# A change to a kernel

A Trainium2 kernel in raw Bass. Each change is traced through the code before it is run; then its result is given, and at the end why.

## The inputs

From the reference program:

~~~python
D_MODEL = 1024
BATCH = 1
SEQ = 256
DEPTH = 2
N_META = 16
RWKV_HEAD_DIM = 64
RWKV_WIDTH = D_MODEL // 4
RWKV_HEADS = RWKV_WIDTH // RWKV_HEAD_DIM
DECAY_LORA = 32
AAA_LORA = 32
GATE_LORA = 64
DIFF_QK_DIM = 64
DIFF_V_DIM = 2 * DIFF_QK_DIM
DIFF_WIDTH = D_MODEL // 2
DIFF_HEADS = DIFF_WIDTH // DIFF_V_DIM
CONV_WIDTH = D_MODEL - RWKV_WIDTH - DIFF_WIDTH
CONV_K = 3
ROPE_THETA = 500000.0
ROPE_DIM = DIFF_QK_DIM // 4
Q_BLOCK = 128
D_FF = 2816
N_EXPERTS = 8
TOP_K = 2
MOE_BLOCK = 256
N_DENSE = (DEPTH + 1) // 2
N_MOE = DEPTH // 2
NORM_EPS = 1e-6
RWKV_GN_EPS = 64e-5
SUBLN_EPS = 1e-5
NEG_INF = -1e30
RWKV_COLS = 3 * RWKV_WIDTH + DECAY_LORA + AAA_LORA + GATE_LORA
DIFF_COLS = 2 * DIFF_HEADS * 2 * DIFF_QK_DIM + DIFF_HEADS * DIFF_V_DIM
CONV_COLS = 3 * CONV_WIDTH
IN_COLS = RWKV_COLS + DIFF_COLS + CONV_COLS
kernel_name = "hymba_rwkv7_diffattn_shortconv_moe"
~~~

The reference program's inputs, by name, type and shape:

~~~text
x: float32 [1, 256, 1024]
meta_tokens: float32 [16, 1024]
mix_norm_g: float32 [2, 1024]
w_in: float32 [2, 1024, 3200]
tm_mu: float32 [2, 896]
tm_w0: float32 [2, 256]
tm_w_decay_up: float32 [2, 32, 256]
tm_a0: float32 [2, 256]
tm_w_a_up: float32 [2, 32, 256]
tm_w_g_up: float32 [2, 64, 256]
tm_k_k: float32 [2, 256]
tm_k_a: float32 [2, 256]
tm_r_k: float32 [2, 4, 64]
tm_gn_g: float32 [2, 256]
tm_gn_b: float32 [2, 256]
da_q_norm_g: float32 [2, 64]
da_k_norm_g: float32 [2, 64]
da_lambda_q1: float32 [2, 64]
da_lambda_k1: float32 [2, 64]
da_lambda_q2: float32 [2, 64]
da_lambda_k2: float32 [2, 64]
da_subln_g: float32 [2, 128]
sc_conv_w: float32 [2, 3, 256]
w_out: float32 [2, 1024, 1024]
ffn_norm_g: float32 [2, 1024]
ffn_w_gate: float32 [1, 1024, 2816]
ffn_w_up: float32 [1, 1024, 2816]
ffn_w_down: float32 [1, 2816, 1024]
router_w: float32 [1, 1024, 8]
moe_w_gate: float32 [1, 8, 1024, 2816]
moe_w_up: float32 [1, 8, 1024, 2816]
moe_w_down: float32 [1, 8, 2816, 1024]
~~~

## The kernel

This version passes the check below. Parts that the changes do not touch are left out, as marked.

~~~python
import math
from collections import namedtuple
from contextlib import ExitStack
import numpy as np
import concourse.bass as bass
from concourse import mybir
F32 = mybir.dt.float32
F32R = mybir.dt.float32r
I32 = mybir.dt.int32
U32 = mybir.dt.uint32
ALU = mybir.AluOpType
ACT = mybir.ActivationFunctionType
AXX = mybir.AxisListType.X
P = 128
D = 1024
DC = D // P
SEQ = 256
# ... lines 18 to 22 left out
DEPTH = 2
# ... lines 24 to 28 left out
NE = 8
TOPK = 2
IN_COLS = 3200
NCH = IN_COLS // P
RWKV_CH, Q_CH, K_CH, V_CH, BG_CH, CG_CH, U_CH = 0, 7, 11, 15, 19, 21, 23
LAM_INIT = [0.8 - 0.6 * math.exp(-0.3 * i) for i in range(DEPTH)]
NORM_EPS, GN_EPS, SUB_EPS = 1e-6, 64e-5, 1e-5
CH = 32
NCHUNK = -(-T // CH)
E_HALF = math.exp(-0.5)
CAP = 96
MAXO = (SEQ * TOPK) // CAP
NIT = NE + MAXO + 1
# ... lines 42 to 47 stand in the diff
PIECE = 2 * P
ROWS = 48
(MIXG, FFNG, MU, W0, A0, KK, KA, RK, GNG, GNB, QG, KG, SUBG, CONV, LAMQ, LAMK) = (
    0, 8, 16, 23, 25, 27, 29, 31, 33, 35, 37, 38, 39, 40, 46, 47)
FIRSTS = (MIXG, FFNG, MU, W0, A0, KK, KA, RK, GNG, GNB, QG, KG, SUBG, CONV, LAMQ, LAMK, ROWS)
def column(l, k):
    g = max(i for i, first in enumerate(FIRSTS) if first <= k)
    return DEPTH * FIRSTS[g] + (FIRSTS[g + 1] - FIRSTS[g]) * l + k - FIRSTS[g]
CONSTS = ["ident", "ones", "blk", "rope", "m16t", "m16", "moff", "m32s", "m32i", "causal", "tri"]
WIDE = ["cos", "sin", "reset", "iota"]
def constants():
    r = np.arange(P)
    a, b = r[:, None], r[None, :]
    c = {
        "ident": a == b,
        "ones": np.ones((P, P)),
# ... lines 64 to 80 left out
    cos, sin = np.ones((P, T), np.float32), np.zeros((P, T), np.float32)
# ... lines 82 to 85 left out
    iota = np.broadcast_to(np.arange(CAP * -(-SEQ // CAP)), (P, CAP * -(-SEQ // CAP)))
    parts = [np.asarray(c[n], np.float32) for n in CONSTS] + [cos, sin, reset, iota]
    return np.ascontiguousarray(np.concatenate([np.asarray(x, np.float32) for x in parts], axis=1))
def build(nc, A, out):
    ctx = ExitStack()
    with ctx:
        def sb(name, shape, dt=F32):
            return ctx.enter_context(nc.sbuf_tensor(name, shape, dt))
        def sems(*names):
            return namedtuple("Semaphores", names)(*(ctx.enter_context(nc.semaphore(n)) for n in names))
        ps = ctx.enter_context(nc.psum_tensor("ps", [P, 8, 512], F32))
        hT = sb("hT", [P, DC, T])
        hnT = sb("hnT", [P, DC, T])
        ring_small = sb("ring_small", [P, SMALL_RING, SLOT])
# ... lines 100 to 102 left out
        wide = CAP * -(-SEQ // CAP)
        cst = sb("cst", [P, P * len(CONSTS) + 3 * T + wide])
        C = namedtuple("Tables", CONSTS)(*(cst[:, P * k:P * k + P] for k in range(len(CONSTS))))
        o = P * len(CONSTS)
        cosT, sinT, resetT = (cst[:, o + k * T:o + (k + 1) * T] for k in range(3))
        iotaT = cst[:, o + 3 * T:o + 3 * T + wide]
# ... lines 109 to 112 left out
        router = sb("router", [P, DC, NE])
        ARENA = 33216
        arena_at = nc.sbuf_base
        arena = sb("arena", [P, ARENA])
        used = [0]
        def carve(*shape):
            n = int(np.prod(shape))
            v = arena[:, used[0]:used[0] + n]
            used[0] += n
            assert used[0] <= ARENA, used[0]
            if len(shape) == 1:
                return v
            names = "abcd"[:len(shape)]
            return v.rearrange(f"p ({' '.join(names)}) -> p {' '.join(names)}",
                               **{n: s for n, s in zip(names, shape)})
        def carve_parts(name, *shape):
            o = -(-used[0] // 8) * 8
            used[0] = o
            carve(int(np.prod(shape)))
            return nc.alloc_sbuf_tensor_at(name, [P, *shape], F32R, offset=arena_at + 4 * o)
        projT = carve(NCH, T + 2)
        sqT = carve(DC, T)
        used[0] = o_at = -(-used[0] // 8) * 8
        oT = carve(DC, T)
        hxT = carve(7, T)
        lora = carve(T)
        lora_w = carve(RW)
        eT, cumT, PtT, AtT, KtT, KhT, aT, gT, kkT, bT, BtT, RtT, bonusT, kks = (carve(2, T) for _ in range(14))
        cvT = kks
        tok_at = used[0]
        tokAV = carve(3, 2, 256)
        tokBK = carve(2, 2, 256)
        mark = used[0]
        m16, mt16, moff, m2, mt2, ntm, qm = (carve(4, P) for _ in range(7))
        rbm, rkm = ([carve(4, P), carve(4, P), carve(4, TILES[2][1])] for _ in range(2))
        wT = carve(2, T)
        nv = carve(256)
        zTok = carve(3, 256)
        uTok = carve(3, 256)
        stT = carve(NCHUNK, 2, NR)
        pst = carve(2, NR)
# ... lines 154 to 160 left out
        used[0] = mark
        xTok = carve(3, D)
        used[0] = o_at
        xp_hi = carve_parts("xp_hi", DC, T)
        used[0] = tok_at
        xp_lo = carve_parts("xp_lo", DC, T)
        assert used[0] <= mark
        used[0] = mark
        wp_hi, wp_lo = carve_parts("wp_hi", IN_PARTS, SLOT), carve_parts("wp_lo", IN_PARTS, SLOT)
        used[0] = 0
        big = carve(BIG_RING - SMALL_RING, SLOT)
        w_hi = carve_parts("w_hi", PARTS, SLOT)
        mark = used[0]
        low_at = used[0] = ARENA - PARTS * SLOT
        w_lo = carve_parts("w_lo", PARTS, SLOT)
        used[0] = mark
        xd_hi, xd_lo = carve_parts("xd_hi", DC, T), carve_parts("xd_lo", DC, T)
        hd_hi, hd_lo = carve_parts("hd_hi", FC, T), carve_parts("hd_lo", FC, T)
        sgd = carve(2, 2, T)
        assert used[0] <= low_at
        hmd = sgd
        used[0] = mark
        xm_hi, xm_lo = carve_parts("xm_hi", DC, CAP), carve_parts("xm_lo", DC, CAP)
        hm_hi, hm_lo = carve_parts("hm_hi", FC, CAP), carve_parts("hm_lo", FC, CAP)
        y_hi, y_lo = carve_parts("y_hi", D), carve_parts("y_lo", D)
        ohT = carve_parts("ohT", SEQ)
        sgm = carve(2, PIECE)
        hmTok = carve(2, PIECE)
        hnTok = carve(NT, D)
        oneh = carve(NT, CAP)
        gsel = carve(NT, 1)
        gslot = carve(1)
        lgS, sel, posx, gates, oh1, oh2, top8 = (carve(NT, NE) for _ in range(7))
# ... lines 194 to 199 stand in the diff
        fsum = sb("fsum", [1, 2, NIT])
# ... lines 201 to 207 stand in the diff
        def rows_piece(w, r0):
            return w[r0:r0 + PIECE, :].rearrange("(c p) n -> p c n", p=P)
        def mixer_loads(l):
            for n0 in range(0, IN_COLS, PIECE):
                n = min(PIECE, IN_COLS - n0)
                yield cols_piece(w_in[l], n0, n), DC * n
            for n0 in range(0, D, PIECE):
                yield cols_piece(w_out[l], n0, PIECE), SLOT
        def ffn_loads(g, u, d):
            for s in range(FF // PIECE):
                yield cols_piece(g, s * PIECE, PIECE), SLOT
                yield cols_piece(u, s * PIECE, PIECE), SLOT
            for s in range(FF // PIECE):
# ... lines 221 to 227 stand in the diff
            if k < MIXN:
                s = k % SMALL_RING
            elif k < MIXN + FFNN:
                s = (k - MIXN + MIXN % SMALL_RING) % BIG_RING
            else:
                s = (k - STATIC + SMALL_RING) % SMALL_RING
            slot_of.append(s)
            prior.append(last[s])
# ... lines 236 to 245 stand in the diff
            "x_mm", "h_ready", "sq_ready", "nsum_mm", "root_ready", "kk_max", "rs_ready", "hn_ready",
            "proj_mm", "proj_act", "proj_dve",
            "shift_d", "hx_ready", "lora_act", "lora_sig", "lora_mm", "lora_out",
            "decay_ready", "exp_ready", "kk_sq", "kk_mm", "bonus_pre", "bonus_mm", "til_ready",
            "tok_mm", "tok_ready", "mat_mm", "mat_ev", "lvl_mm", "lvl_act", "lvl_dve", "q1_ready",
            "wt_mm", "wt_act", "nv_ready",
            "u_mm", "u_ready", "st_mm", "st_ready", "y_mm", "y_sb",
            "gn_mm", "gn_cent", "gn_sq", "gn_root", "gn_inv", "oa_ready", "oc_ready",
            "qk_sq", "qk_mm", "qg_ready", "qcos_ready", "rot_mm", "rot_read", "qk_ready",
            "vt_mm", "vt_ready", "lam_prod", "lam_mm", "lam_exp",
            "sc_mm", "mx_ready", "p_ready", "pd_ready", "pt_mm", "pt_ready", "o_mm", "o_sb", "osq_ready",
            "ob_mm", "ob_root", "ob_inv", "ob_ready", "wout_mm",
# ... lines 258 to 261 left out
            "hntok_mm", "hntok_ready", "lg_mm", "gap_ready", "gap_exp", "sel_ready", "pos_mm", "table_ready",
# ... lines 263 to 266 left out
        def freed(k):
            if MIXN <= k < MIXN + FFNN:
                return S.lo_ready, k - MIXN + 1
            l, q = (0, k) if k < MIXN else (1, k - MIXN - FFNN)
            n_in = -(-IN_COLS // PIECE)
            if q < n_in:
                return S.wp_lo_ready, n_in * l + q + 1
            return S.wout_mm, DC * l + 2 * (q - n_in) + 2
        block = ctx.enter_context(nc.Block())
        def vc(l, k, n=1):
            return vcol[:, column(l, k):column(l, k) + n]
        def bc(ap, n):
            return ap.unsqueeze(1).broadcast_to([ap.shape[0], n, ap.shape[1]])
        def tail(ap, n):
            return ap.unsqueeze(len(ap.shape)).broadcast_to(list(ap.shape) + [n])
# ... lines 282 to 311 left out
        def _(sp):
            sp.dma_start(cst[:], A["consts"]).then_inc(S.consts_in, 16)
            sp.dma_start(xTok[0:META, 0, :], A["meta_tokens"]).then_inc(S.x_in, 16)
            sp.dma_start(xTok[META:P, 0, :], A["x"][0, 0:P - META, :]).then_inc(S.x_in, 16)
            sp.dma_start(xTok[:, 1, :], A["x"][0, P - META:2 * P - META, :]).then_inc(S.x_in, 16)
            sp.dma_start(xTok[0:META, 2, :], A["x"][0, 2 * P - META:SEQ, :]).then_inc(S.x_in, 16)
            sp.wait_ge(S.params_act, 16 * len(tall))
            sp.wait_ge(S.params_pool, 16 * len(halves))
            k = 0
            for stage in (mixer_loads(0),
                          ffn_loads(A["ffn_w_gate"][0], A["ffn_w_up"][0], A["ffn_w_down"][0]),
                          mixer_loads(1)):
                for src, width in stage:
                    s = slot_of[k]
                    if prior[k] is not None:
                        sp.wait_ge(*freed(prior[k]))
                    if MIXN <= k < MIXN + FFNN and SMALL_RING <= s:
                        sp.wait_ge(S.h_ready, 2 * DC)
                    dst = slot(s)[:, 0:width].rearrange("p (c n) -> p c n", c=src.shape[1])
                    sp.dma_start(dst, src).then_inc(loaded[s], 16)
                    k += 1
            def item_loads(i, expert, first, end):
                pieces = list(ffn_loads(*(A[n][0, expert] for n in ("moe_w_gate", "moe_w_up", "moe_w_down"))))
                for j in range(first, end):
                    src = pieces[j][0]
# ... lines 337 to 346 stand in the diff
                item_loads(i, i, SMALL_RING, FFNN)
                item_loads(i + 1, i + 1, 0, PARTS)
            sp.wait_ge(S.table_ready, 1)
            n_items = sp.value_load(ntab[0:1, 0:1], min_val=NE, max_val=NE + MAXO)
            with sp.Fori(NE - 1, n_items) as i:
                expert = sp.value_load(tab[0:1, 0, bass.ds(i, 1)], min_val=0, max_val=NE - 1)
                item_loads(i, expert, PARTS, FFNN)
                expert = sp.value_load(tab[0:1, 0, bass.ds(i + 1, 1)], min_val=0, max_val=NE - 1)
                item_loads(i + 1, expert, 0, PARTS)
            for i, (t0, n) in enumerate(OUT_TILES):
                sp.wait_ge(S.out_act, i + 1)
                sp.wait_ge(S.out_dve, i + 1)
                sp.dma_start(out[0, t0 - META:t0 - META + n, :], hnTok[0:n, i, :]).then_inc(S.out_stored, 16)
            sp.wait_ge(S.out_stored, 16 * NT)
        @block.gpsimd
        def _(pool):
            done = [0]
            def step(ins):
                done[0] += 1
                ins.then_inc(S.pool_chain, 1)
                pool.wait_ge(S.pool_chain, done[0])
            def qk_cosine(l, k):
                pool.wait_ge(S.qg_ready, 8 * l + 4 * k + 4)
                pool.tensor_tensor(cur(Q_CH + 4 * k, 4), hnT[:, 4 * k:4 * k + 4, :], bc(cosT, 4),
                                   ALU.mult).then_inc(S.qcos_ready, 1)
            for first, half, src in halves:
                row = DEPTH * first
                pool.dma_start(vrow[row:row + DEPTH, 64 * half:64 * half + 64], src).then_inc(S.params_pool, 16)
            for k, eps in enumerate((NORM_EPS, GN_EPS, SUB_EPS)):
                pool.memset(epsT[:, k:k + 1], eps).then_inc(S.eps_set, 1)
            for l in range(DEPTH):
# ... lines 378 to 388 left out
                for j in range(3):
# ... lines 390 to 394 left out
                    if j:
                        step(pool.tensor_tensor(oT[:, 6:8, :], oT[:, 6:8, :], cvT, ALU.add))
# ... lines 397 to 399 left out
        def _(act):
            for first, src in tall:
                row = DEPTH * first
                act.dma_start(vrow[row:row + src.shape[0], :], src).then_inc(S.params_act, 16)
# ... lines 404 to 415 left out
            def inverse_root(dst, tmp, src, scale, eps, logged, done, k):
                bias = {} if eps is None else {"bias": epsT[:, eps:eps + 1]}
                act.activation(tmp, src, ACT.Ln, scale=scale, **bias).then_inc(logged, 1)
                act.wait_ge(logged, k)
                act.activation(dst, tmp, ACT.Exp, scale=-0.5).then_inc(done, 1)
# ... lines 421 to 426 left out
            def in_high(l, q):
                k, n = (MIXN + FFNN) * l + q, min(PIECE, IN_COLS - PIECE * q)
                act.wait_ge(loaded[slot_of[k]], 16 * load_value[k])
                if q >= IN_PARTS:
                    act.wait_ge(S.proj_mm, NCH * l + 2 * (q - IN_PARTS) + 2)
                act.activation(wp_hi[:, q % IN_PARTS, 0:DC * n], slot(slot_of[k])[:, 0:DC * n],
# ... lines 433 to 438 left out
            def rwkv_lora_out(l):
                act.wait_ge(S.vhalf_ready, DEPTH)
                for k, dst in ((0, eT), (1, aT)):
                    act.wait_ge(S.lora_mm, 3 * l + k + 1)
                    for p in range(2):
                        act.activation(dst[:, p, :], ps[:, 2 + 2 * k + p, 0:T], ACT.Tanh, scale=0.5,
# ... lines 445 to 453 left out
            def rwkv_tok(l):
                k = 0
                for i, (t0, n) in enumerate(TILES):
                    for bank, dst in ((4, tokAV), (5, tokBK))[:2 if i < 2 else 1]:
                        k += 1
                        act.wait_ge(S.tok_mm, 5 * l + k)
                        act.activation(dst[0:n, i], ps[0:n, bank, :].rearrange("p (a b) -> p a b", a=2),
                                       ACT.Copy).then_inc(S.tok_ready, 1)
            def rwkv_levels(l, i):
# ... lines 463 to 465 left out
                def copy(dst, bank, need):
                    act.wait_ge(S.lvl_mm, at + need)
                    act.activation(dst[0:n, :, 0:n], ps[0:n, bank, :].rearrange("p (h t) -> p h t", h=4)[:, :, 0:n],
# ... lines 469 to 554 left out
            def output(l, h):
                act.wait_ge(S.o_mm, 4 * l + h + 1)
                act.activation(oat[:, h, :], ps[:, 3, 0:T], ACT.Copy).then_inc(S.o_sb, 1)
                act.wait_ge(S.o_sb, 4 * l + h + 1)
                act.activation(sqT[:, h, :], oat[:, h, :], ACT.Square).then_inc(S.osq_ready, 1)
            def high(g, slot_no, value, parts):
                act.wait_ge(loaded[slot_no], value)
                if parts is not None:
                    act.wait_ge(S.parts_used, parts)
                act.activation(w_hi[:, g % PARTS, :], slot(slot_no), ACT.Copy).then_inc(S.hi_ready, 1)
            def dense_high(j):
# ... lines 566 to 573 stand in the diff
                if l:
                    act.wait_ge(S.h_ready, DC * (2 * l + 1))
                squares(2 * l)
                in_high(l, 0)
                norm_root(2 * l)
                act.dma_start(lora_w[0:32, :], A["tm_w_decay_up"][l]).then_inc(S.lora_w_in, 16)
                act.dma_start(lora_w[32:64, :], A["tm_w_a_up"][l]).then_inc(S.lora_w_in, 16)
                act.dma_start(lora_w[64:128, :], A["tm_w_g_up"][l]).then_inc(S.lora_w_in, 16)
                for c in range(DC):
                    act.wait_ge(S.hn_ready, 2 * DC * l + c + 1)
                    act.activation(xp_hi[:, c, :], hnT[:, c, :], ACT.Copy).then_inc(S.xp_hi_ready, 1)
# ... lines 585 to 606 left out
                if l == 0:
# ... lines 608 to 614 left out
                    for j in range(FFNN):
                        s = j // 2
                        if j % 2 and s < FC // 2:
# ... lines 618 to 621 left out
                            act.activation(sgd[:, s % 2], ps[:, b:b + 2, 0:T], ACT.Silu).then_inc(S.silu_ready, 1)
                        if j + PARTS < FFNN:
                            dense_high(j + PARTS)
# ... lines 625 to 640 left out
            for j in range(1, PARTS):
                item_high(0, j)
            def gathered_high(i):
                for half in range(2):
                    act.wait_ge(S.gather_mm, 2 * i + (half + 1))
                    act.activation(xm_hi[:, 4 * half:4 * half + 4, :],
                                   ps[:, 4 + half, 0:4 * CAP].rearrange("p (c t) -> p c t", c=4),
                                   ACT.Copy).then_inc(S.xm_hi_ready, 1)
            def slots_turned(i):
                act.wait_ge(S.oht_mm, i + 1)
# ... lines 651 to 659 stand in the diff
                    if j + PARTS < FFNN:
                        item_high(i, j + PARTS)
                    elif j < FFNN - 1:
                        item_high(i + 1, j + PARTS - FFNN)
                    if j % 2 and s < FC // 2:
                        act.wait_ge(S.parts_used, i * FFNN + (FFNN + j + 1))
                        if s >= 2:
                            act.wait_ge(S.mhid_prod, i * (FC // 2) + (s - 1))
                        act.activation(sgm[0:CAP, s % 2, :], ps[0:CAP, s % 2, 0:PIECE],
                                       ACT.Silu).then_inc(S.msilu_ready, 1)
                    if j % 2 and 1 <= s <= FC // 2:
                        act.wait_ge(S.ht_mm, i * (FC // 2) + s)
                        act.activation(hm_hi[:, 2 * s - 2:2 * s, :],
                                       ps[:, 4 + (s - 1) % 2, 0:2 * CAP].rearrange("p (c t) -> p c t", c=2),
                                       ACT.Copy).then_inc(S.hm_hi_ready, 1)
                act.wait_ge(S.parts_used, i * FFNN + 2 * FFNN)
                for z in range(2):
                    act.activation(y_hi[0:CAP, 512 * z:512 * z + 512], ps[0:CAP, 6 + z, :], ACT.Copy,
                                   scale=gslot[0:CAP, :]).then_inc(S.y_hi_ready, 1)
                item_high(i + 1, PARTS - 1)
# ... lines 680 to 686 left out
        def _(dve):
            done = [0]
            def step(ins):
                done[0] += 1
                ins.then_inc(S.dve_chain, 1)
                dve.wait_ge(S.dve_chain, done[0])
# ... lines 693 to 700 left out
            def in_low(l, q):
                k, n = (MIXN + FFNN) * l + q, min(PIECE, IN_COLS - PIECE * q)
                dve.wait_ge(S.wp_hi_ready, (NCH // 2 + 1) * l + q + 1)
                dve.tensor_tensor(wp_lo[:, q % IN_PARTS, 0:DC * n], slot(slot_of[k])[:, 0:DC * n],
                                  wp_hi[:, q % IN_PARTS, 0:DC * n], ALU.subtract).then_inc(S.wp_lo_ready, 1)
            def hx(l, c):
                dve.scalar_tensor_tensor(out=hxT[:, c, :], in0=sqT[:, c, :], scalar=vc(l, MU + c),
                                         in1=cur(c)[:, 0, :], op0=ALU.mult, op1=ALU.add).then_inc(S.hx_ready, 1)
            R, K, V = hxT[:, 0:2, :], hxT[:, 2:4, :], hxT[:, 4:6, :]
            def prep(l, n):
# ... lines 711 to 713 left out
                if n == 7:
# ... lines 715 to 717 left out
                    dve.tensor_scalar(lora[64:128, :], lora[64:128, :], 0.5, 0.5, ALU.mult,
                                      ALU.add).then_inc(S.lora_sig, 1)
# ... lines 720 to 722 left out
                if n == 11:
                    dve.wait_ge(S.lora_out, 5 * l + 4)
                    step(dve.tensor_scalar(eT, eT, 0.5 * E_HALF, 0.5 * E_HALF, ALU.mult, ALU.add))
                    step(dve.tensor_scalar(aT, aT, 0.5, 0.5, ALU.mult, ALU.add))
                    for p in range(2):
                        step(dve.tensor_tensor_scan(cumT[:, p, :], resetT, eT[:, p, :], 0.0, ALU.mult, ALU.add))
# ... lines 729 to 739 left out
                if n == 15:
                    for p in range(2):
                        step(dve.tensor_scalar(bT[:, p, :], aT[:, p, :], -1.0, vc(l, KA + p), ALU.add, ALU.mult))
                    step(dve.scalar_tensor_tensor(out=K, in0=bT, scalar=1.0, in1=K, op0=ALU.add, op1=ALU.mult))
# ... lines 744 to 772 left out
            def masked(dst, bank, mask, n):
                for q in range(2):
                    ins = dve.tensor_tensor(dst[0:n, q::2, 0:n],
                                            ps[0:n, bank + q, 0:256].rearrange("p (a t) -> p a t", a=2)[:, :, 0:n],
                                            bc(mask[0:n, 0:n], 2), ALU.mult)
                ins.then_inc(S.mat_ev, 1)
            def matrices(l, i):
# ... lines 780 to 782 left out
                def half(k):
                    dst, mask = ((ntm, C.m32s), (rbm[i], C.m32i), (rkm[i], C.m32i))[k // 2]
                    dve.wait_ge(S.mat_mm, at + 3 + k)
                    dve.tensor_tensor(dst[0:n, k % 2::2, 0:n],
                                      ps[0:n, 7, 0:256].rearrange("p (a t) -> p a t", a=2)[:, :, 0:n],
                                      bc(mask[0:n, 0:n], 2), ALU.mult).then_inc(S.mat_ev, 1)
                dve.wait_ge(S.mat_mm, at + 1)
                masked(mt16, 4, C.m16t, n)
                dve.wait_ge(S.mat_mm, at + 2)
                masked(m16, 6, C.m16, n)
                masked(moff, 6, C.moff, n)
                yield
                dve.wait_ge(S.mat_ev, (3 + HALVES) * g + 1)
                dve.tensor_tensor(qm[0:n, :, 0:n], mt16[0:n, :, 0:n], bc(C.ident[0:n, 0:n], 4),
                                  ALU.add).then_inc(S.q1_ready, 1)
# ... lines 798 to 800 left out
                def add_to_q(need, have):
# ... lines 802 to 804 left out
                    dve.tensor_tensor(qm[0:n, :, 0:n], quad(6, n), qm[0:n, :, 0:n], ALU.add).then_inc(S.lvl_dve, 1)
# ... lines 806 to 835 left out
            def chain(l):
                dve.wait_ge(S.wt_act, 6 * l + 6)
                for c in range(NCHUNK):
# ... lines 839 to 841 left out
                    else:
                        dve.wait_ge(S.u_mm, 8 * l + c)
                        for q in range(2):
                            u, z = (x[r:r + n, i, :].rearrange("p (a q v) -> p q a v", q=2, v=NR)[:, q]
                                    for x in (uTok, zTok))
                            ins = dve.tensor_tensor(u, ps[r:r + n, 4 + q, 0:128].rearrange("p (a v) -> p a v", a=2), z,
                                                    ALU.add)
# ... lines 849 to 856 left out
                    else:
                        step(dve.tensor_tensor(pst, stT[:, c], tail(PtT[:, :, CH * c + CH - 1], NR), ALU.mult))
                        dve.wait_ge(S.st_mm, 8 * l + c + 1)
                        dve.tensor_tensor(stT[:, c + 1], new, pst, ALU.add).then_inc(S.st_ready, 1)
                    dve.wait_ge(S.st_ready, 8 * l + c + 1)
                    yield
            def group_norm(l):
                dve.wait_ge(S.gn_mm, 2 * l + 1)
                dve.scalar_tensor_tensor(out=eT, in0=ps[:, 4:6, 0:T], scalar=-1.0 / NR, in1=eT, op0=ALU.mult,
                                         op1=ALU.add).then_inc(S.gn_cent, 1)
# ... lines 867 to 870 left out
                for p in range(2):
                    step(dve.tensor_scalar(eT[:, p, :], eT[:, p, :], vc(l, GNG + p), vc(l, GNB + p), ALU.mult, ALU.add))
                step(dve.tensor_tensor(eT, eT, bonusT, ALU.add))
                dve.tensor_tensor(oT[:, 0:2, :], eT, gT, ALU.mult).then_inc(S.oa_ready, 1)
                yield
            def qk_norm_rope(l, k):
# ... lines 877 to 880 left out
                dve.tensor_tensor(y, ps[:, 0:4, 0:T], bc(sinT, 4), ALU.mult).then_inc(S.rot_read, 1)
                dve.wait_ge(S.rot_read, 2 * l + k + 1)
                step(dve.tensor_tensor(x, x, y, ALU.add))
# ... lines 884 to 894 left out
            def softmax(l):
# ... lines 896 to 900 left out
                def maxima(u):
# ... lines 902 to 905 left out
                    step(dve.tensor_reduce(stat[0:n, b, 4:6], ps[0:n, 0:2, 0:m], AXX, ALU.max))
# ... lines 907 to 941 left out
                    if 1 <= u < 13:
                        difference(u - 1)
                    if u == 13:
                        normalised(3)
                    yield
            def low(g, slot_no):
                dve.tensor_tensor(w_lo[:, g % PARTS, :], slot(slot_no), w_hi[:, g % PARTS, :],
                                  ALU.subtract).then_inc(S.lo_ready, 1)
            def dense_low(j):
                dve.wait_ge(S.hi_ready, j + 1)
# ... lines 952 to 958 stand in the diff
            in_low(0, 0)
            dve.wait_ge(S.vcol_mm, 1)
            dve.tensor_copy(vcol[:], ps[:, 2, 0:DEPTH * ROWS]).then_inc(S.vcol_ready, 1)
            dve.wait_ge(S.vcol_ready, 1)
            for l in range(DEPTH):
                dve.tensor_scalar(vhalf[:, l, 0:2], vc(l, W0, 2), 0.5, None, ALU.mult)
                dve.tensor_scalar(vhalf[:, l, 2:4], vc(l, A0, 2), 0.5, None, ALU.mult).then_inc(S.vhalf_ready, 1)
                dve.tensor_scalar(small[:, 8 + l:9 + l], vc(l, SUBG), 1.0 - LAM_INIT[l], None, ALU.mult)
                dve.tensor_tensor(small[:, l:l + 1], vc(l, LAMQ), vc(l, LAMK), ALU.mult).then_inc(S.lam_prod, 1)
            def lambdas():
                dve.wait_ge(S.lam_exp, 2)
                step(dve.tensor_tensor(small[:, 6:8], small[:, 2:4], small[:, 4:6], ALU.subtract))
                for l in range(DEPTH):
                    step(dve.tensor_scalar(small[:, 6 + l:7 + l], small[:, 6 + l:7 + l], LAM_INIT[l], None, ALU.add))
            for l in range(DEPTH):
# ... lines 974 to 990 left out
                for c in range(DC):
                    dve.wait_ge(S.wout_mm, DC * l + c + 1)
                    dve.tensor_tensor(hT[:, c, :], ps[:, c, 0:T], hT[:, c, :], ALU.add).then_inc(S.h_ready, 1)
# ... lines 994 to 996 left out
                if l == 0:
# ... lines 998 to 1003 left out
                    for j in range(FFNN):
# ... lines 1005 to 1010 left out
                        if j + PARTS < FFNN:
                            dense_low(j + PARTS)
                        if j % 2 and s < FC // 2:
                            dve.wait_ge(S.hd_hi_ready, s + 1)
                            dve.tensor_tensor(hd_lo[:, 2 * s:2 * s + 2, :], hmd[:, s % 2], hd_hi[:, 2 * s:2 * s + 2, :],
                                              ALU.subtract).then_inc(S.hd_lo_ready, 1)
                    for c in range(DC):
                        if c < DC - 1:
                            dve.wait_ge(S.down_mm, c + 1)
                        else:
# ... lines 1021 to 1026 stand in the diff
                step(dve.max(top8[:, i, :], lgS[:, i, :]))
                step(dve.max_index(idx8[:, i, :], top8[:, i, :], lgS[:, i, :]))
            dve.tensor_tensor(gw[:, :, 1], top8[:, :, 1], top8[:, :, 0], ALU.subtract).then_inc(S.gap_ready, 1)
            step(dve.tensor_copy(fidx, idx8[:, :, 0:2]))
            for j, oh in ((0, oh1), (1, oh2)):
                step(dve.tensor_tensor(oh, bc(iotaT[:, 0:NE], NT), tail(fidx[:, :, j], NE), ALU.is_equal))
            dve.tensor_tensor(sel, oh1, oh2, ALU.add).then_inc(S.sel_ready, 1)
            dve.wait_ge(S.gap_exp, 1)
            step(dve.tensor_scalar(gw[:, :, 0], gw[:, :, 1], 1.0, None, ALU.add))
            step(dve.reciprocal(gw[:, :, 0], gw[:, :, 0]))
            step(dve.tensor_tensor(gw[:, :, 1], gw[:, :, 1], gw[:, :, 0], ALU.mult))
            for j, oh in ((0, oh1), (1, oh2)):
                step(dve.tensor_tensor(oh, oh, tail(gw[:, :, j], NE), ALU.mult))
            step(dve.tensor_tensor(gates, oh1, oh2, ALU.add))
            dve.wait_ge(S.pos_mm, 1)
            step(dve.tensor_copy(posx, ps[:, 1, 0:NT * NE].rearrange("p (i e) -> p i e", e=NE)))
            step(dve.scalar_tensor_tensor(out=posx, in0=posx, scalar=1.0, in1=sel, op0=ALU.add, op1=ALU.mult))
            step(dve.tensor_scalar(posx, posx, -1.0, None, ALU.add))
            def one_hot(k):
                if k is None:
                    e, first = 0, 0
                else:
                    e = dve.value_load(tab[0:1, 0, bass.ds(k, 1)], min_val=0, max_val=NE - 1)
                    first = dve.value_load(tab[0:1, 1, bass.ds(k, 1)], min_val=0, max_val=wide - CAP)
                for i, (t0, n) in enumerate(OUT_TILES):
                    dve.tensor_scalar(oneh[0:n, i, :], iotaT[0:n, bass.ds(first, CAP)], posx[0:n, i, bass.ds(e, 1)],
                                      None, ALU.is_equal)
                dve.tensor_copy(gsel, gates[:, :, bass.ds(e, 1)]).then_inc(S.oneh_ready, 1)
            def gathered_low(i):
                for half in range(2):
                    dve.wait_ge(S.xm_hi_ready, 2 * i + (half + 1))
                    dve.tensor_tensor(xm_lo[:, 4 * half:4 * half + 4, :],
                                      ps[:, 4 + half, 0:4 * CAP].rearrange("p (c t) -> p c t", c=4),
                                      xm_hi[:, 4 * half:4 * half + 4, :], ALU.subtract).then_inc(S.xm_lo_ready, 1)
            def slot_gates(i):
                dve.wait_ge(S.gslot_mm, i + 1)
                dve.tensor_copy(gslot[0:CAP, :], ps[0:CAP, 7, 0:1]).then_inc(S.gslot_ready, 1)
# ... lines 1064 to 1092 stand in the diff
                    s = j // 2
                    if j + PARTS < FFNN:
                        item_low(i, j + PARTS)
                    elif j + PARTS == FFNN:
                        item_low(i + 1, 0)
                    if j == FC + 2:
                        one_hot(i + 1)
                    if j % 2 and s < FC // 2:
                        dve.wait_ge(S.msilu_ready, i * (FC // 2) + (s + 1))
                        dve.tensor_tensor(hmTok[0:CAP, s % 2, :], ps[0:CAP, 2 + s % 2, 0:PIECE], sgm[0:CAP, s % 2, :],
                                          ALU.mult).then_inc(S.mhid_prod, 1)
                    if j % 2 and 1 <= s <= FC // 2:
                        dve.wait_ge(S.hm_hi_ready, i * (FC // 2) + s)
                        dve.tensor_tensor(hm_lo[:, 2 * s - 2:2 * s, :],
                                          ps[:, 4 + (s - 1) % 2, 0:2 * CAP].rearrange("p (c t) -> p c t", c=2),
                                          hm_hi[:, 2 * s - 2:2 * s, :], ALU.subtract).then_inc(S.hm_lo_ready, 1)
                for z in range(2):
                    dve.wait_ge(S.y_hi_ready, 2 * i + (z + 1))
                    dve.scalar_tensor_tensor(out=y_lo[0:CAP, 512 * z:512 * z + 512], in0=ps[0:CAP, 6 + z, :],
                                             scalar=gslot[0:CAP, :], in1=y_hi[0:CAP, 512 * z:512 * z + 512],
# ... lines 1113 to 1115 left out
                for c in range(DC):
                    dve.wait_ge(S.scat_mm, DC * i + (c + 1))
                    dve.tensor_tensor(hT[:, c, META:T], ps[:, c % 4, 0:SEQ], hT[:, c, META:T],
                                      ALU.add).then_inc(S.h_item, 1)
# ... lines 1120 to 1125 left out
        def _(pe):
# ... lines 1127 to 1132 left out
            def piece_view(k, n):
                return slot(slot_of[k])[:, 0:DC * n].rearrange("p (c n) -> p c n", c=DC)
            def norm_sum(idx):
                for c in range(DC):
                    if c % 4 == 0:
                        pe.wait_ge(S.sq_ready, 2 * idx + c // 4 + 1)
                    ins = mm(ps[:, NORM_BANK[idx], 0:T], C.ones, sqT[:, c, :], start=c == 0, stop=c == DC - 1)
# ... lines 1140 to 1165 left out
            def head_sums(bank, x, signal):
                for p in range(x.shape[1]):
                    ins = mm(ps[:, bank + p, 0:T], C.blk, x[:, p, :], start=True, stop=True)
                ins.then_inc(signal, 1)
            def token_rows(l):
                V = hxT[:, 4:6, :]
                k = 0
                for i, (t0, n) in enumerate(TILES):
                    for bank, (x, y) in ((4, (AtT, V)), (5, (bT, KhT)))[:2 if i < 2 else 1]:
# ... lines 1175 to 1178 left out
                        for j, z in enumerate((x, y)):
                            for p in range(2):
                                ins = pe.transpose(ps[0:n, bank, 256 * j + P * p:256 * j + P * p + P],
                                                   z[:, p, t0:t0 + n], C.ident)
                        ins.then_inc(S.tok_mm, 1)
                        k += 1
            def matrices(l, i):
# ... lines 1186 to 1239 left out
                if i < 2:
                    for h in range(4):
                        ins = pe.transpose(ps[0:n, 4, P * h:P * h + n], qm[0:n, h, 0:n], C.ident[0:n, 0:n])
# ... lines 1243 to 1329 left out
            def attention(l):
                yield
                for i, (t0, n) in enumerate(TILES):
                    for h in range(4):
                        ins = pe.transpose(ps[0:n, i, P * h:P * h + P], cur(V_CH + h)[:, 0, t0:t0 + n], C.ident)
                    ins.then_inc(S.vt_mm, 1)
                yield
                for k in range(2):
# ... lines 1338 to 1346 left out
                    for c in range(4):
                        ins = mm(ps[:, c, 0:T], C.rope, hnT[:, 4 * k + c, :], start=True, stop=True)
# ... lines 1349 to 1351 left out
                def scores(u):
# ... lines 1353 to 1357 left out
                    for c in range(2):
# ... lines 1359 to 1361 left out
                        ins = mm(ps[0:n, c, t0:m], C.ident[0:n, 0:n], C.causal[0:n, 0:n],
                                 start=False, stop=True, skip_group_check=True)
                    ins.then_inc(S.sc_mm, 1)
                def turn(u):
# ... lines 1366 to 1370 left out
                    for k in range(i + 1):
                        k0, kn = TILES[k]
                        ins = pe.transpose(ps[0:kn, 2, P * k:P * k + n], pd[0:n, u % 2, k0:k0 + kn], C.ident[0:n, 0:n])
                    ins.then_inc(S.pt_mm, 1)
                def values(h):
# ... lines 1376 to 1383 left out
                for u in range(14):
                    if u < 12:
                        scores(u)
                    if u >= 4 and u % 3 == 1:
                        values(u // 3 - 1)
# ... lines 1389 to 1391 left out
                    if u >= 4 and u % 3 == 1:
                        h = u // 3 - 1
                        pe.wait_ge(S.osq_ready, 4 * l + h + 1)
                        mm(ps[:, 3, 0:T], C.ones, sqT[:, h, :], start=True, stop=True).then_inc(S.ob_mm, 1)
                    yield
            EARLY = 4
            def w_out_chunk(l, d):
                k = (MIXN + FFNN) * l + -(-IN_COLS // PIECE) + d // 2
                if d % 2 == 0:
                    pe.wait_ge(loaded[slot_of[k]], 16 * load_value[k])
# ... lines 1402 to 1409 left out
            def project_out(l):
                pe.wait_ge(S.oa_ready, l + 1)
                for d in range(DC):
                    if d < EARLY:
                        k = (MIXN + FFNN) * l + -(-IN_COLS // PIECE) + d // 2
# ... lines 1415 to 1419 left out
                    ins.then_inc(S.wout_mm, 1)
            def split_products(out, lhs, rhs, first, last, swap=False):
                pairs = ((0, 0), (0, 1), (1, 0))
                for k, (a, b) in enumerate(pairs):
                    ins = mm(out, lhs[a], rhs[b], start=first and k == 0, stop=last and k == 2)
                return ins
            def weights(j, width):
                return [w[:, j % PARTS, :].rearrange("p (c n) -> p c n", n=width) for w in (w_hi, w_lo)]
            pe.wait_ge(S.consts_in, 16)
            pe.wait_ge(S.x_in, 64)
            for c in range(DC):
                if c >= 2:
                    pe.wait_ge(S.h_ready, c - 1)
                for i, (t0, n) in enumerate(TILES):
                    ins = pe.transpose(ps[:, c % 2, t0:t0 + n], xTok[0:n, i, P * c:P * c + P], C.ident[0:n, 0:n])
# ... lines 1435 to 1439 left out
            pe.transpose(ps[:, 2, 0:nr], vrow[0:nr, :], C.ident[0:nr, 0:nr]).then_inc(S.vcol_mm, 1)
            pe.wait_ge(S.lam_prod, DEPTH)
            mm(ps[:, 3, 0:DEPTH], C.ones[0:64, :], small[0:64, 0:DEPTH], start=True, stop=True).then_inc(S.lam_mm, 1)
            mm(ps[:, 4, 0:DEPTH], C.ones[64:P, :], small[64:P, 0:DEPTH], start=True, stop=True).then_inc(S.lam_mm, 1)
# ... lines 1444 to 1499 left out
            for i, (t0, n) in enumerate(OUT_TILES):
                ins = group(ps[0:n, 0, NE * i:NE * i + NE], ((hnT[:, c, t0:t0 + n], router[:, c, :])
                                                             for c in range(DC)))
            ins.then_inc(S.lg_mm, 1)
            for k in range(2 * NT):
# ... lines 1505 to 1508 left out
                for c in range(4):
                    ins = pe.transpose(ps[0:n, 2 + half, P * c:P * c + P], hnT[:, 4 * half + c, t0:t0 + n], C.ident)
                ins.then_inc(S.hntok_mm, 1)
            pe.wait_ge(S.sel_ready, 1)
            for i, (t0, n) in enumerate(OUT_TILES):
                group(ps[0:n, 1, NE * i:NE * i + NE],
                      [(C.ones[:, 0:n], sel[:, j, :]) for j in range(i)] + [(C.tri[0:n, 0:n], sel[0:n, i, :])])
            group(ps[0:1, 1, NT * NE:(NT + 1) * NE], [(C.ones[0:n, 0:1], sel[0:n, i, :]) for i, (t0, n) in enumerate(OUT_TILES)]
                  ).then_inc(S.pos_mm, 1)
            pe.wait_ge(S.hntok_ready, 2 * NT)
            def gather(i):
                pe.wait_ge(S.oneh_ready, i + 1)
                for c in range(DC):
                    ins = group(ps[:, 4 + c // 4, CAP * (c % 4):CAP * (c % 4) + CAP],
# ... lines 1523 to 1526 left out
            def turn_slots():
                for i, (t0, n) in enumerate(OUT_TILES):
                    ins = pe.transpose(ps[0:CAP, 6, t0 - META:t0 - META + n], oneh[0:n, i, :], C.ident[0:n, 0:n])
                ins.then_inc(S.oht_mm, 1)
                group(ps[0:CAP, 7, 0:1], ((oneh[0:n, i, :], gsel[0:n, i, :]) for i, (t0, n) in enumerate(OUT_TILES))
# ... lines 1532 to 1534 left out
            pe.wait_ge(S.table_ready, 1)
            n_items = pe.value_load(ntab[0:1, 0:1], min_val=NE, max_val=NE + MAXO)
            with pe.Fori(0, n_items) as it:
                pairs = FC // 2
                for j in range(FFNN):
                    pe.wait_ge(S.lo_ready, it * FFNN + (FFNN + j + 1))
                    s, z = j // 2, j % 2
                    if j < 2 * pairs:
# ... lines 1543 to 1547 left out
                        for c in range(DC):
                            if j == 0 and c % 4 == 0:
                                pe.wait_ge(S.xm_lo_ready, 2 * it + (c // 4 + 1))
                            ins = split_products(ps[0:CAP, 2 * z + s % 2, 0:PIECE], [x[:, c, :] for x in (xm_hi, xm_lo)],
                                                 [x[:, c, :] for x in w], c == 0, c == DC - 1)
                    else:
# ... lines 1554 to 1559 left out
                        for f in (2 * q, 2 * q + 1):
                            for y in range(2):
                                ins = split_products(ps[0:CAP, 6 + y, :], [x[:, f, :] for x in (hm_hi, hm_lo)],
# ... lines 1563 to 1565 left out
                    if z == 1 and 1 <= s <= pairs:
# ... lines 1567 to 1569 left out
                        for half in range(2):
                            ins = pe.transpose(ps[:, 4 + (s - 1) % 2, CAP * half:CAP * half + CAP],
                                               hmTok[0:CAP, (s - 1) % 2, P * half:P * half + P], C.ident[0:CAP, 0:CAP])
                        ins.then_inc(S.ht_mm, 1)
                gather(it + 1)
                for c in range(DC):
# ... lines 1576 to 1581 left out
                    for part, y in enumerate((y_hi, y_lo)):
                        ins = mm(ps[:, c % 4, 0:SEQ], y[0:CAP, P * c:P * c + P], ohT[0:CAP, :],
# ... lines 1584 to 1586 left out
            for i, (t0, n) in enumerate(OUT_TILES):
                for half in range(2):
                    for c in range(4):
                        ins = pe.transpose(ps[0:n, 2 * (i % 2) + half, P * c:P * c + P], hT[:, 4 * half + c, t0:t0 + n],
                                           C.ident)
                    ins.then_inc(S.out_mm, 1)
_OUT = (1, SEQ, D)
def kernel(**inputs):
# ... lines 1595 to 1598 left out
    for name, value in list(inputs.items()) + [("consts", constants())]:
        a = np.ascontiguousarray(value)
        arrays[f"in_{name}"] = a
        A[name] = nc.dram_tensor(f"in_{name}", a.shape, mybir.dt.from_np(a.dtype), kind="ExternalInput").ap()
# ... lines 1603 to 1606 left out
~~~

## The check

Each version is built for the chip and then run in the instruction-level simulator with its race detector on. The run must end, and the outputs must be finite and agree with the reference within bounds. A version can fail by a data race, a semaphore race, a deadlock, NaN or inf, wrong values, a read of memory that it has not written, or a refusal by the build. The simulator fills memory that was never written with NaN and refuses most reads of bytes that still belong to an earlier tile.

## Change 1, to the kernel above

~~~diff
--- before.py
+++ after.py
@@ -42,6 +42,7 @@
 NFLAG = NE * (-(-SEQ // CAP) - 1)
 SMALL_RING = 5
 BIG_RING = 6
+ITEM_RING = 9
 PARTS = 3
 IN_PARTS = 2
 SLOT = 2048
@@ -194,6 +195,8 @@
         fidx, gw = carve(NT, 2), carve(NT, 2)
         cnt, flag, incl, ev, ov = (carve(NFLAG) for _ in range(5))
         eqg, pick = carve(MAXO, NFLAG), carve(MAXO, NFLAG)
+        used[0] = -(-used[0] // 8) * 8
+        more = carve(ITEM_RING - BIG_RING, SLOT)
         assert used[0] <= low_at
         tab = sb("tab", [1, 2, NIT], I32)
         ntab = sb("ntab", [1, 1], I32)
@@ -201,7 +204,9 @@
         stat = sb("stat", [P, 2, 6])
         idx8 = sb("idx8", [P, NT, 8], U32)
         def slot(s):
-            return ring_small[:, s, :] if s < SMALL_RING else big[:, s - SMALL_RING, :]
+            if s < SMALL_RING:
+                return ring_small[:, s, :]
+            return big[:, s - SMALL_RING, :] if s < BIG_RING else more[:, s - BIG_RING, :]
         w_in, w_out = A["w_in"], A["w_out"]
         def cols_piece(w, n0, n):
             return w[:, n0:n0 + n].rearrange("(c p) n -> p c n", p=P)
@@ -221,7 +226,7 @@
                 yield rows_piece(d, s * PIECE), SLOT
         MIXN, FFNN = -(-IN_COLS // PIECE) + D // PIECE, 3 * FF // PIECE
         STATIC = 2 * MIXN + FFNN
-        slot_of, prior, filled = [], [], [0] * BIG_RING
+        slot_of, prior, filled = [], [], [0] * ITEM_RING
         last = [None] * BIG_RING
         load_value = []
         for k in range(STATIC):
@@ -236,10 +241,10 @@
             last[s] = k
             filled[s] += 1
             load_value.append(filled[s])
-        item_prior = [max(k for k in range(-FFNN, j) if (k % FFNN) % BIG_RING == j % BIG_RING) for j in range(FFNN)]
-        per_item = [len(range(s, FFNN, BIG_RING)) for s in range(BIG_RING)]
+        item_prior = [max(k for k in range(-FFNN, j) if (k % FFNN) % ITEM_RING == j % ITEM_RING) for j in range(FFNN)]
+        per_item = [len(range(s, FFNN, ITEM_RING)) for s in range(ITEM_RING)]
         assert FFNN % PARTS == 0
-        loaded = [ctx.enter_context(nc.semaphore(f"piece_in_slot{s}")) for s in range(BIG_RING)]
+        loaded = [ctx.enter_context(nc.semaphore(f"piece_in_slot{s}")) for s in range(ITEM_RING)]
         S = sems(
             "consts_in", "params_act", "params_pool", "x_in", "lora_w_in", "out_stored", "router_in",
             "eps_set", "pads_zero", "vcol_mm", "vcol_ready", "vhalf_ready", "dve_chain", "pool_chain",
@@ -337,10 +342,12 @@
                     if j != 2 * FFNN // 3:
                         after = item_prior[j + 1 if j + 1 == 2 * FFNN // 3 else j]
                         sp.wait_ge(S.lo_ready, i * FFNN + (FFNN + after + 1))
-                    dst = slot(j % BIG_RING).rearrange("p (c n) -> p c n", c=src.shape[1])
-                    sp.dma_start(dst, src).then_inc(loaded[j % BIG_RING], 16)
-            sp.wait_ge(S.wout_mm, 2 * DC)
-            item_loads(0, 0, 0, PARTS)
+                    dst = slot(j % ITEM_RING).rearrange("p (c n) -> p c n", c=src.shape[1])
+                    sp.dma_start(dst, src).then_inc(loaded[j % ITEM_RING], 16)
+            for j in range(SMALL_RING):
+                sp.wait_ge(*freed(last[j]))
+                if j < PARTS:
+                    item_loads(0, 0, j, j + 1)
             with sp.Fori(0, NE - 1) as i:
                 item_loads(i, i, PARTS, SMALL_RING)
                 sp.wait_ge(S.h_ready, 4 * DC)
@@ -566,8 +573,8 @@
                 k = MIXN + j
                 high(j, slot_of[k], 16 * load_value[k], j - PARTS + 1 if j >= PARTS else None)
             def item_high(i, j):
-                q = j % BIG_RING
-                high(j, q, i * (16 * per_item[q]) + 16 * (filled[q] + j // BIG_RING + 1),
+                q = j % ITEM_RING
+                high(j, q, i * (16 * per_item[q]) + 16 * (filled[q] + j // ITEM_RING + 1),
                      i * FFNN + (FFNN + j - PARTS + 1))
             for l in range(DEPTH):
                 log_exp_table()
@@ -651,9 +658,9 @@
                 act.activation(ohT[0:CAP, :], ps[0:CAP, 6, 0:SEQ], ACT.Copy).then_inc(S.oht_ready, 1)
             gathered_high(0)
             slots_turned(0)
+            act.preload_act_table(ACT.Silu)
             act.wait_ge(S.table_ready, 1)
             n_items = act.value_load(ntab[0:1, 0:1], min_val=NE, max_val=NE + MAXO)
-            act.preload_act_table(ACT.Silu)
             with act.Fori(0, n_items) as i:
                 for j in range(FFNN):
                     s = j // 2
@@ -952,7 +959,7 @@
                 low(j, slot_of[MIXN + j])
             def item_low(i, j):
                 dve.wait_ge(S.hi_ready, i * FFNN + (FFNN + j + 1))
-                low(j, j % BIG_RING)
+                low(j, j % ITEM_RING)
             for c in range(DC):
                 dve.wait_ge(S.x_mm, c + 1)
                 dve.tensor_copy(hT[:, c, :], ps[:, c % 2, 0:T]).then_inc(S.h_ready, 1)
@@ -1021,6 +1028,11 @@
                             dve.wait_ge(S.parts_used, FFNN)
                         dve.tensor_tensor(hT[:, c, :], ps[:, c, 0:T], hT[:, c, :], ALU.add).then_inc(S.h_ready, 1)
             item_low(0, 0)
+            for r in range(NFLAG // NE):
+                dve.tensor_copy(ev[0:1, NE * r:NE * r + NE], iotaT[0:1, 0:NE])
+                dve.memset(ov[0:1, NE * r:NE * r + NE], float(CAP * (r + 1)))
+            step(dve.memset(fsum[:], 0.0))
+            step(dve.tensor_copy(fsum[0:1, 0, 0:NE], iotaT[0:1, 0:NE]))
             dve.wait_ge(S.lg_mm, 1)
             step(dve.tensor_copy(lgS, ps[:, 0, 0:NT * NE].rearrange("p (i e) -> p i e", e=NE)))
             for i in range(NT):
@@ -1064,29 +1076,23 @@
             assert PARTS == 3
             step(dve.tensor_copy(cnt[0:1, 0:NE], ps[0:1, 1, NT * NE:(NT + 1) * NE]))
             one_hot(None)
+            for r in range(NFLAG // NE):
+                step(dve.tensor_scalar(flag[0:1, NE * r:NE * r + NE], cnt[0:1, 0:NE], float(CAP * (r + 1)), None,
+                                       ALU.is_gt))
+            step(dve.tensor_tensor_scan(incl[0:1, :], C.ones[0:1, 0:NFLAG], flag[0:1, :], 0.0, ALU.mult, ALU.add))
+            dve.tensor_scalar(ntab[:], incl[0:1, NFLAG - 1:NFLAG], float(NE), None, ALU.add)
+            step(dve.tensor_tensor(incl[0:1, :], incl[0:1, :], flag[0:1, :], ALU.mult))
+            step(dve.tensor_tensor(eqg[0:1], bc(incl[0:1, :], MAXO), tail(iotaT[0:1, 1:1 + MAXO], NFLAG), ALU.is_equal))
+            for row, values in ((0, ev), (1, ov)):
+                step(dve.tensor_tensor(pick[0:1], eqg[0:1], bc(values[0:1, :], MAXO), ALU.mult))
+                step(dve.tensor_reduce(fsum[0:1, row, NE:NE + MAXO], pick[0:1], AXX, ALU.add))
+            dve.tensor_copy(tab[:], fsum[:]).then_inc(S.table_ready, 1)
             dve.tensor_copy(small[:, 10:11], small[:, 9:10]).then_inc(S.h_item, DC)
             gathered_low(0)
             for j in range(1, PARTS):
                 item_low(0, j)
+            dve.wait_ge(S.table_ready, 1)
             slot_gates(0)
-            for r in range(NFLAG // NE):
-                step(dve.tensor_scalar(flag[0:1, NE * r:NE * r + NE], cnt[0:1, 0:NE], float(CAP * (r + 1)), None,
-                                       ALU.is_gt))
-                step(dve.tensor_copy(ev[0:1, NE * r:NE * r + NE], iotaT[0:1, 0:NE]))
-                step(dve.memset(ov[0:1, NE * r:NE * r + NE], float(CAP * (r + 1))))
-            step(dve.tensor_tensor_scan(incl[0:1, :], C.ones[0:1, 0:NFLAG], flag[0:1, :], 0.0, ALU.mult, ALU.add))
-            step(dve.memset(fsum[:], 0.0))
-            step(dve.tensor_scalar(fsum[0:1, 1, NIT - 1:NIT], incl[0:1, NFLAG - 1:NFLAG], float(NE), None, ALU.add))
-            step(dve.tensor_copy(ntab[:], fsum[0:1, 1, NIT - 1:NIT]))
-            step(dve.memset(fsum[0:1, 1, NIT - 1:NIT], 0.0))
-            step(dve.tensor_tensor(incl[0:1, :], incl[0:1, :], flag[0:1, :], ALU.mult))
-            step(dve.tensor_tensor(eqg[0:1], bc(incl[0:1, :], MAXO), tail(iotaT[0:1, 1:1 + MAXO], NFLAG), ALU.is_equal))
-            step(dve.tensor_copy(fsum[0:1, 0, 0:NE], iotaT[0:1, 0:NE]))
-            for row, values in ((0, ev), (1, ov)):
-                step(dve.tensor_tensor(pick[0:1], eqg[0:1], bc(values[0:1, :], MAXO), ALU.mult))
-                step(dve.tensor_reduce(fsum[0:1, row, NE:NE + MAXO], pick[0:1], AXX, ALU.add))
-            dve.tensor_copy(tab[:], fsum[:]).then_inc(S.table_ready, 1)
-            dve.wait_ge(S.table_ready, 1)
             n_items = dve.value_load(ntab[0:1, 0:1], min_val=NE, max_val=NE + MAXO)
             with dve.Fori(0, n_items) as i:
                 for j in range(FFNN):
~~~

### Trace

**Step 1, the diff in order.**
- `ITEM_RING = 9` is added; item pieces cycle through nine slots, static pieces still through six.
- `more = carve(3, SLOT)` is placed after `pick`, and `slot(s)` sends 6, 7 and 8 there.
- SP uses `j % ITEM_RING` and replaces the wait `wout_mm >= 2*DC` by one `freed(last[j])` wait per small slot.
- `item_high` and `item_low` use the new modulus.
- ACT preloads Silu before the `table_ready` wait.
- DVE fills `ev`, `ov` and `fsum` before `lg_mm`, computes the table before `gathered_low(0)`, and writes `ntab` (I32) directly by `tensor_scalar`. Its `table_ready` wait now precedes `slot_gates(0)`.

**Step 2, space and position of `more`.** Here T = 272, DC = 8, FC = 22, NT = 2, NFLAG = 8·2 = 16 and MAXO = 5.
- `big` is 0..2048 and `w_hi` ends at 8192.
- `xm` parts end at 9728, `hm` parts at 13952, `y` parts at 16000, `ohT` at 16256, `sgm` at 16768, `hmTok` at 17280 and `hnTok` at 19328.
- `oneh` ends at 19520, `gsel` and `gslot` at 19523, seven tables of 16 at 19635, `fidx` and `gw` at 19643, five flag rows at 19723, `eqg` and `pick` at 19883.
- Rounded to 19888, `more` takes 6144 words and ends at 26032. `low_at` is 33216 − 6144 = 27072. The slack is 1040 words, or 4160 bytes per partition, so the assertion holds and `w_lo` is untouched.

**Step 3, ring arithmetic.** MIXN = 13 + 4 = 17, FFNN = 33, STATIC = 67. `per_item` is 4 for slots 0..5 (slot 5 holds 5, 14, 23, 32) and 3 for slots 6..8 (slot 6 holds 6, 15, 24).
- `item_prior[0]`: k = −6 is piece 27, slot 0. The wait is `lo_ready >= 33i + 28`, exactly the conversion of piece 27 of the item before.
- `item_prior[5]` = −1 (piece 32); `item_prior[6]` = −9 (piece 24, slot 6); `item_prior[9]` = 0.
- Middle: j = 21 waits for `item_prior[22]` = 13, value 33i+47, covering its own prior 12; j = 22 skips the wait and goes to slot 4, whose prior is that 13.
- Last: j = 32 goes to slot 5 after piece 23.

Nothing overwrites an unconverted piece: `low` reads the slot after `hi_ready`, so one wait covers the ACT and DVE reads.

**Step 4, load counts.** Could `item_high` wait for a wrong count? For q = 6, `filled[6]` is 0, so item 0 piece 6 waits 16, piece 15 waits 32, piece 24 waits 48, and item 1 piece 6 waits 48 + 16 = 64: the fourth DMA. For q = 0 the wait is 16·(filled+1) for piece 0 and 16·(filled+4) for piece 27; item 1 adds 64. The Trainium skill (DMA page) warns that two DMAs in flight on one semaphore can satisfy a wait falsely. Here the next item DMA into a slot follows `lo_ready` of the item piece before it in that slot, which followed the full count, so between item pieces there is never a second in flight.

**Step 5, early loads of item 0.** The last static pieces in slots 0..4 are 62..66, since (67−67+5)%5 restarts at 0 and k = 66 gives 4. `freed(62)`: l = 1, q = 12 gives `wp_lo_ready >= 13+13 = 26`, the final conversion of layer 1. `freed(63..66)` give `wout_mm` >= 10, 12, 14, 16.
- j = 0 overwrites slot 0 after ACT and DVE are done with piece 62.
- j = 1 overwrites slot 1 after output chunks 0 and 1. TensorE matmuls complete in program order, so `wout_mm` 10 also covers the partial chunks of that piece.
- j = 3 and 4 only wait; the loads come as `item_loads(0, 0, 3, 5)` in the loop, by then with `wout_mm` at 16.

Their waits on `loaded` by ACT and PE lie before the signals SP waits for, so no new increment can meet an old wait. The `lo_ready >= 28..30` inside `item_loads` is long met after 33 dense conversions. These slots lie in `ring_small`, outside the arena.

**Step 6, first write of `more`.** j = 6, 7, 8 of item 0 have trivial `lo_ready` waits (25, 26, 27), so what protects the mixer's arena buffers at 19888..26032? The calls for slot 5 and above come after `sp.wait_ge(S.h_ready, 4 * DC)`. h_ready gains 8 initially, 8 from mixer 0, 8 dense and 8 from mixer 1, so 32 is the end of mixer 1. The last increments follow `wout_mm` 16, itself after `oa_ready`, the attention outputs and the convolution. PE and DVE earlier work is behind these in queue; ACT's results are consumed through PE or DVE waits. The final norm's `sqT` (6850..9026) and `hnT` lie outside the range. Some norm temporaries are in lines left out; no printed line places one there.

**Step 7, the early constants.** `ev` and `ov` sit near 19690, memory of a mixer table whose PE readers precede `wout_mm` 16, which DVE has already waited for. The dense region there is finished as well. Their writes have no increment; the following `step(dve.memset(fsum[:], 0.0))` is on the same strict FIFO with a wait, and they are read only many steps later. No slot or other carve covers them until the read in `pick`.

**Step 8, the table.** `cnt` is stepped, then both `flag` rows, then the scan. Is `ntab` ordered? It reads `incl` after a stepped scan; the next instruction overwrites `incl` in place. That is write after read on one element. The Vector pages describe a later operation starting after the pipe empties, with the visibility hazard on read after write, so the earlier operand is already consumed. `ntab` itself is read only after `table_ready`, signalled several stepped instructions later.
The I32 output is legal: VectorE computes in fp32 and the values are 8..13. `fsum` is zeroed, gets 0..7 in row 0, and the reductions fill 8..12 of both rows; index 13 remains 0. The removed count in `fsum[.., NIT-1]` was zeroed before, so `tab` is equal.

**Step 9, circular waits.** The table needs only `pos_mm`, already waited, so DVE reaches `gathered_low(0)`. PE's gather needs `oneh_ready`, given by `one_hot(None)` earlier. ACT's `slots_turned(0)` comes from PE without the table. DVE's own `table_ready` wait follows its increment. SP can run ahead nine pieces and then awaits `lo_ready`, which depends on pieces already issued. At the item edge, loads 0..2 of i+1 wait for pieces 27..29 of item i, all loaded earlier. No cycle appears.

**Step 10, Silu preload.** After `slots_turned(0)` ACT needs only Silu and Copy; Exp for `gap_exp` was needed by the DVE work that gives `gates` and `oneh`, so it is past. The ScalarE page lists plain copy in every set. Exchanging the preload with the wait changes nothing in values.

**Step 11, forecast.** No fault followed from the printed lines. The riskiest access is the DMA into `more` over former mixer memory, closed by `sp.wait_ge(S.h_ready, 4 * DC)`; next is the adjacent overwrite of `incl`, closed by the order of the one DVE queue. The version is expected to pass, with a leftover risk of an unseen temporary in the arena.

Verdict before the run: it passes the check (chance of passing: 84 in 100).

### Result

The version failed with a data race.

~~~text
RaceCondition: Single-core race (core 0)
WRITE(arena) without proper synchronization with prior op READ(arena) which is DVE instruction #687, but this WRITE is only synchronized with DVE instructions through #686.
Prior Instruction I-3229 : DVE TensorScalarPtr wait:S[dve_chain]>=170 out=[dt.int32@ntab_set:[[1, 1], [1, 1]]] in=[dt.float32@arena_set+19690:[[33216, 1], [1, 1]], 8] op0=AluOpType.add reverse0=False op1=AluOpType.bypass reverse1=False apply_transpose=False is_tensor_scalar_addr=False is_scalar_tensor_tensor=False is_tensor_tensor_scan=False negate_second_output=False 
Current Instruction I-3230 : DVE TensorTensor out=[dt.float32@arena_set+19675:[[33216, 1], [1, 16]]] in=[dt.float32@arena_set+19675:[[33216, 1], [1, 16]], dt.float32@arena_set+19659:[[33216, 1], [1, 16]]] op=AluOpType.mult  update:S[dve_chain]++1
~~~

## Trying a fix

The message names I-3229, the `ntab` `tensor_scalar` (DVE #687), which reads one word at arena+19690, and I-3230, the product that overwrites `incl`, 16 words from 19675. Since 19675 + 15 = 19690, `incl[NFLAG - 1]` is common to both. The prior instruction's own wait is `dve_chain >= 170`; it raises nothing. The product follows with no new wait, so DVE completion is known only through #686, the scan. The added bare `dve.tensor_scalar(ntab[:], ...)` set this off; the old code stepped that read. Step 8 judged the order wrongly from the queue. The repair has to supply a completion wait between read and overwrite. Stepping the read does so and keeps the direct I32 write. The bare `ev` and `ov` fills are covered by the stepped `fsum` memset before any reader, so they need no change.

~~~diff
--- before.py
+++ after.py
@@ -1081,5 +1081,5 @@
                                        ALU.is_gt))
             step(dve.tensor_tensor_scan(incl[0:1, :], C.ones[0:1, 0:NFLAG], flag[0:1, :], 0.0, ALU.mult, ALU.add))
-            dve.tensor_scalar(ntab[:], incl[0:1, NFLAG - 1:NFLAG], float(NE), None, ALU.add)
+            step(dve.tensor_scalar(ntab[:], incl[0:1, NFLAG - 1:NFLAG], float(NE), None, ALU.add))
             step(dve.tensor_tensor(incl[0:1, :], incl[0:1, :], flag[0:1, :], ALU.mult))
             step(dve.tensor_tensor(eqg[0:1], bc(incl[0:1, :], MAXO), tail(iotaT[0:1, 1:1 + MAXO], NFLAG), ALU.is_equal))
~~~

The stepped read raises `dve_chain` and DVE waits for that count before the product, so the read of word 19690 is complete before it is overwritten. `step` counts at build time and this code lies outside the loops, so later chain values stay consistent. No space or ring count changes. The remaining risk is a second fault hidden behind this one, mainly in the nine-slot loads over former mixer memory or in the early `freed` waits; their printed arithmetic holds. Chance of passing: 88 in 100.

The patched version passed the check.

The pass confirms that stepping the read removes the reported race; nothing was run on a chip. It cures the fault at the cost of one completion wait and keeps the direct I32 write and the early table. One phrase of the try is false: "Step 8 judged the order wrongly from the queue". Step 8 argued from the pipe that empties; step 11 named the queue. The run reported no further fault.

## Why change 1 failed

The deciding rule comes from the message: for this check, DVE queue order alone does not order a write after an earlier read of the same bytes. The writer needs a wait from which the reader's completion follows, such as one on an increment of the reader or of a later DVE compute instruction, or an explicit drain.

Before the change, the same element was read by a stepped write into `fsum`, and that wait stood before the in-place product.

Chip harm is unclear. The Trainium skill's VectorE page measures stale same-engine reads after writes; this pair is an overwrite after a read.

The trace in hindsight. Step 8 went wrong. It found the exact pair, "write after read on one element", and closed it with "the earlier operand is already consumed". That took the pipe drain as a general order. The same Trainium skill page says that a next operation which is not held starts earlier, and that the drain is not a visibility fence.

The diff showed the gap. The removed line was `step(dve.tensor_scalar(fsum[0:1, 1, NIT - 1:NIT], ...))`; the added one dropped `step`, directly before an in-place write of its source.

Step 11 repeated the error by naming this overwrite as closed "by the order of the one DVE queue". Step 7 also mentions strict FIFO, but there the wait of the following `step` orders the `ev` and `ov` writes. The ring counts, load values and arena offsets in steps 2 to 5 hold when recounted, and the patched version passed with them unchanged.

To carry over. When a change merges or moves stepped DVE instructions, check each one left without an increment against every later DVE instruction up to the next wait on an increment of a later DVE instruction, including a read whose source one of them overwrites. Under this checker, queue order does not close that pair.
